# A change to a kernel

A Trainium2 kernel in raw Bass. Each change is traced through the code before it is run; then its result is given, and at the end why.

## The inputs

From the reference program:

~~~python
D_MODEL = 1024
BATCH = 1
SEQ = 256
DEPTH = 2
DEC_BATCH = 8
DEC_SEQ = 1
PAST_LEN = 256
PAGE_SIZE = 128
N_A_LAYERS = DEPTH // 2
N_B_LAYERS = DEPTH - N_A_LAYERS
N_DENSE = (DEPTH + 1) // 2
N_MOE = DEPTH // 2
GLA_HEADS = 4
GLA_KEY_DIM = D_MODEL // 2
GLA_VAL_DIM = D_MODEL
GLA_DK = GLA_KEY_DIM // GLA_HEADS
GLA_DV = GLA_VAL_DIM // GLA_HEADS
GLA_GATE_RANK = 16
GLA_GATE_NORM = 16.0
GLA_CHUNK = 64
GLA_IN_DIM = 2 * GLA_KEY_DIM + 2 * GLA_VAL_DIM + GLA_GATE_RANK
SB_HEADS = 16
SB_HEAD_DIM = D_MODEL // SB_HEADS
SB_QBLOCK = 128
SB_BIAS_INIT = -7.0
D_FF = 2816
N_EXPERTS = 8
TOP_K = 2
D_FF_EXPERT = 3584
EPS = 1e-6
kernel_name = "yoco_gla_stickbreaking_adaln_decoder_step"
~~~

The reference program's inputs, by name, type and shape:

~~~text
x_prompt: float32 [1, 256, 1024]
x_sample: float32 [8, 1, 1024]
cache_k: float32 [20, 128, 16, 64]
cache_v: float32 [20, 128, 16, 64]
state_gla: float32 [1, 8, 4, 128, 256]
page_table: int32 [8, 2]
c_prompt: float32 [1, 1024]
c_sample: float32 [8, 1024]
ada_w: float32 [2, 1024, 6144]
ada_b: float32 [2, 6144]
norm_mix: float32 [2, 1024]
norm_ffn: float32 [2, 1024]
gla_w_in: float32 [1, 1024, 3088]
gla_w_gate2: float32 [1, 16, 512]
gla_b_gate: float32 [1, 512]
gla_norm: float32 [1, 256]
gla_w_out: float32 [1, 1024, 1024]
kv_norm: float32 [1024]
kv_ada_w: float32 [1024, 2048]
kv_ada_b: float32 [2048]
kv_w: float32 [1024, 2048]
sb_w_q: float32 [1, 1024, 1024]
sb_b: float32 [1, 16]
sb_w_out: float32 [1, 1024, 1024]
ffn_w_gate_up: float32 [1, 1024, 5632]
ffn_w_down: float32 [1, 2816, 1024]
moe_w_router: float32 [1, 1024, 8]
moe_b_router: float32 [1, 8]
moe_w_gate_up: float32 [1, 8, 1024, 7168]
moe_w_down: float32 [1, 8, 3584, 1024]
final_norm: float32 [1024]
final_ada_w: float32 [1024, 2048]
final_ada_b: float32 [2048]
~~~

## The kernel

This version passes the check below. Parts that the changes do not touch are left out, as marked.

~~~python
from contextlib import ExitStack
import concourse.bass as bass
from concourse import mybir
ALU = mybir.AluOpType
ACT = mybir.ActivationFunctionType
AX = mybir.AxisListType
F32 = mybir.dt.float32
F32R = mybir.dt.float32r
U32 = mybir.dt.uint32
I32 = mybir.dt.int32
P = 128
D = 1024
# ... lines 13 to 96 left out
def build(nc, A, O, cap=CAP):
    y_prompt, y_sample, k_prompt, v_prompt, gla_prompt, k_sample, v_sample, gla_sample = O
    ctx = ExitStack()
    with ctx:
# ... lines 101 to 123 left out
        before = sb("before", [P, P])
# ... lines 125 to 133 left out
        psum = ctx.enter_context(nc.psum_tensor("psum", [P, 8 * 512], F32))
# ... lines 135 to 277 left out
        S = {}
# ... lines 279 to 281 left out
        named("consts", "c_zero", "small_loaded", "c_loaded", "x_loaded", "vec_turned", "vec_kept",
# ... lines 283 to 292 left out
              "kv_kept", "kv_stored", "qs_turned", "qs_kept", "q_stored", *(f"q_row{i}_loaded" for i in range(Q_ROWS)),
# ... lines 294 to 440 left out
        def _(eng):
# ... lines 442 to 514 left out
            eng.wait_ge(S["qs_kept"], 1)
# ... lines 516 to 533 left out
            eng.wait_ge(S["kv_kept"], 12)
# ... lines 535 to 584 left out
        def _(eng):
# ... lines 586 to 831 left out
            def turn_kv(i):
# ... lines 833 to 835 left out
                if i >= 2:
                    eng.wait_ge(S["kv_kept"], i - 1)
                for j in range(4):
                    last = eng.transpose(pb[6 + i % 2][0:n, j * P:(j + 1) * P], kvq[:, 4 * q + j, t * P:t * P + n], ident[:])
                last.then_inc(S["kv_turned"], 1)
            eng.wait_ge(S["kept_act"], empt[BLOCK_AT["sb_q", 7]][1])
            eng.wait_ge(S["ada_kept"], 22)
            for j in range(8):
                last = eng.transpose(pb[4 + j // 4][0:NB, (j % 4) * P:(j % 4 + 1) * P], kvq[:, 16 + j, TP:T], ident[:])
            last.then_inc(S["qs_turned"], 1)
            def behind_kv(i):
                if i in TURN_AFTER:
                    if TURN_AFTER[i] == 0:
                        eng.wait_ge(S["ada_kept"], 22)
                    turn_kv(TURN_AFTER[i])
            project("kv", 4, IN_KV, then=behind_kv)
            def z_products(g):
                if g >= 2:
                    eng.wait_ge(S["p_exp"], g - 1)
                to = [pb[2 * (g % 2) + a] for a in range(2)]
                heads = [slice(a * SD, (a + 1) * SD) for a in range(2)]
                for a in range(2):
                    eng.matmul(to[a][:, 0:384], sixty_fourth[:], bias_r[:, 2 * g + a:2 * g + a + 1].to_broadcast([P, 384]),
                               start=True, stop=False, skip_group_check=True)
                for a in range(2):
                    eng.matmul(to[a][:, 0:256].rearrange("p (s t) -> p s t", s=2), ident_r[:],
                               never[:].unsqueeze(1).to_broadcast([P, 2, P]), start=False, stop=False, skip_group_check=True)
                for n, (s, t) in enumerate(((0, 0), (1, 1), (0, 1))):
                    for a in range(2):
                        last = eng.matmul(to[a][:, n * P:(n + 1) * P], kvq[heads[a], g, s * P:(s + 1) * P],
                                          kvq[heads[a], 16 + g, t * P:(t + 1) * P], start=False, stop=True,
                                          skip_group_check=True)
                last.then_inc(S["z_done"], 1)
            def later_sums(g):
                eng.wait_ge(S["l_ready"], g + 1)
                lg = l_buf[:, g % 2, :, :]
                for a in range(2):
                    eng.matmul(pb[2 * (g % 2) + a][:, 0:384], neg_after[:], lg[:, a, :], start=False, stop=False,
                               skip_group_check=True)
                for a in range(2):
                    last = eng.matmul(pb[2 * (g % 2) + a][:, 256:384], neg_ones[:], lg[:, a, P:2 * P], start=False, stop=True,
                                      skip_group_check=True)
                last.then_inc(S["rc_done"], 1)
            def values(g):
                eng.wait_ge(S["p_exp"], g + 1)
                eng.wait_ge(S["hl_ready"], IN_SB_OUT * KC + g)
                pg = p_buf[:, g % 2, :, :]
                to = [pb[4][a * SD:(a + 1) * SD, 0:TP] for a in range(2)]
                v = [slice(D + (2 * g + a) * SD, D + (2 * g + a + 1) * SD) for a in range(2)]
                for n, (s, t) in enumerate(((0, 0), (0, 1), (1, 1))):
                    for a in range(2):
                        last = eng.matmul(to[a][:, t * P:(t + 1) * P], kvtok[:, s, v[a]], pg[:, a, (0, 2, 1)[n] * P:((0, 2, 1)[n] + 1) * P],
                                          start=s == 0, stop=s == t, skip_group_check=True)
                last.then_inc(S["pv_done"], 1)
            def values_s(i):
                landed(eng, "v_cache", i)
                if i == 0:
                    eng.wait_ge(S["exps_s"], 1)
                    eng.wait_ge(S["att_consts"], 4 + 2 * STRIPS)
                vt = slot("v_cache", i)
                for page in range(PAGES):
                    for g in range(STRIPS):
                        a, odd = g % 2, g // 2
                        lo = (odd * 2 + page) * D + a * 512
                        last = eng.matmul(pb[5][g * STRIP:(g + 1) * STRIP, :], zs[:, page, 2 * i + odd, :], vt[:, lo:lo + 512],
                                          start=page == 0, stop=page == PAGES - 1, skip_group_check=True)
                        if page == PAGES - 1:
                            last.then_inc(S["opv_done"], 1)
            def own_rows(i, done):
                eng.wait_ge(S["own_ready"], i + 1)
                eng.wait_ge(S["hl_ready"], IN_SB_OUT * KC + done)
                for j in range(4):
                    last = eng.matmul(rows_s.rearrange("p (a j) b -> p a j b", a=2)[:, :, j, 2 * i:2 * i + 2],
                                      own_v.rearrange("p h d -> p (h d)")[:, j * P:(j + 1) * P],
                                      sel_own.rearrange("p (a o) -> p a o", a=2), start=True, stop=True, skip_group_check=True)
                last.then_inc(S["os_done_all"], 1)
            eng.wait_ge(S["kept_act"], empt[BLOCK_AT["kv", 15]][1])
            eng.wait_ge(S["att_consts"], 4 + 2 * STRIPS)
            eng.wait_ge(S["bias_ready"], 2)
            G = SH // 2
            z_products(0)
# ... lines 917 to 929 stand in the diff
                    ada(4 * ADA_DURING[g], 4 * ADA_DURING[g] + 4, ends=g == G - 1)
                if g + 2 < G:
                    z_products(g + 2)
                if g == 1:
                    eng.wait_ge(S["l_s"], 1)
                    neg = pb[5][:, 0:P].rearrange("p (b h) -> p b h", b=NB), pb[5][:, P:2 * P].rearrange("p (b h) -> p b h", b=NB)
                    eng.matmul(neg[0], neg_after[:], ls[:, 0, :, :], start=True, stop=False, skip_group_check=True)
                    eng.matmul(neg[0], neg_ones[:], ls[:, 1, :, :], start=False, stop=True, skip_group_check=True)
                    eng.matmul(neg[1], neg_after[:], ls[:, 1, :, :], start=True, stop=True, skip_group_check=True).then_inc(S["rcs_done"], 1)
                if g in OWN_DURING:
                    values_s(OWN_DURING[g])
            own_rows(NB // 2 - 1, G)
            eng.wait_ge(S["os_lo"], 1)
            project("sb_out", 2, IN_SB_OUT)
            sum_squares(FFN1)
            eng.wait_ge(S["kept_dve"], empt[-1][1])
            eng.wait_ge(S["ada_kept"], 28)
            ada_whole(28)
            ada_whole(29)
            def turn_h(i):
                t, a = i // 2, i % 2
                if i >= 2:
                    eng.wait_ge(S["h_tok_kept"], i - 1)
                for j in range(4):
                    last = eng.transpose(pb[6 + i % 2][0:TOK[t], j * P:(j + 1) * P], h[:, 4 * a + j, t * P:t * P + TOK[t]], ident[:])
                last.then_inc(S["h_tok_turned"], 1)
            eng.wait_ge(S["hs_ready"], FFN1 + 1)
            for k in range(KC):
                eng.wait_ge(S["h_ready"], LONG_NO[FFN1] * KC + k + 1)
                last = eng.matmul(pb[4][0:NE, 0:T], w_router[:, k, :], h[:, k, :], start=k == 0, stop=k == KC - 1)
            last.then_inc(S["logits_done"], 1)
            ada_turn(28)
            ada_turn(29)
            eng.wait_ge(S["lg_kept"], 1)
            for t in range(TT):
                last = eng.transpose(pb[5][0:TOK[t], t * NE:(t + 1) * NE], lg8[:, t * P:t * P + TOK[t]], ident[0:NE, 0:NE])
            last.then_inc(S["lg_turned"], 1)
            for i in range(2 * TT):
                turn_h(i)
            eng.wait_ge(S["gates_ready"], 1)
            for t in range(TT):
                n = TOK[t]
                to = pb[5][0:n, t * NE:(t + 1) * NE]
                eng.matmul(to, before[0:n, 0:n], chosen[0:n, t, :], start=True, stop=t == 0)
                for s in range(t):
                    eng.matmul(to, ones[:, 0:n], chosen[:, s, :], start=False, stop=s == t - 1)
            for t in range(TT):
                n = TOK[t]
                last = eng.matmul(pb[5][:, TT * NE:(TT + 1) * NE], ones[0:n, :], chosen[0:n, t, :], start=t == 0, stop=t == 2)
            last.then_inc(S["count_done"], 1)
            ada_whole(30)
            def find(e, bank):
                for t in range(TT):
                    last = eng.matmul(bank[:, 2 * e:2 * e + 2], picks[0:TOK[t], e * TT + t, :], token_r[0:TOK[t], t, :],
                                      start=t == 0, stop=t == TT - 1)
                return last
            eng.wait_ge(S["rows_placed"], 1)
            find(0, pb[4]).then_inc(S["rows_found"], 1)
            ada_whole(31)
            ada_turn(30)
            for lo, hi, value in ((1, 4, 3), (4, NE, 4)):
                eng.wait_ge(S["rows_placed"], value)
                for e in range(lo, hi):
                    last = find(e, pb[3])
            last.then_inc(S["rows_found"], 1)
            ada_turn(31)
            eng.wait_ge(S["most_ready"], 1)
            busiest = eng.value_load(most[0:1, 0:1], min_val=0, max_val=T)
            with eng.If(busiest <= cap):
                eng.wait_ge(S["last_gains"], 1)
                for n, row in enumerate((mod[:, GATE[FFN1]:GATE[FFN1] + KC, 0], gain[:, FINAL, :, 0],
                                         mod[:, SHIFT[FINAL]:SHIFT[FINAL] + KC, 0])):
                    last = eng.transpose(pb[2][0:KC, n * P:(n + 1) * P], row, ident[:])
                last.then_inc(S["once_turned"], 1)
                def turn_rows():
                    for a in range(2):
                        for k in range(4):
                            last = eng.transpose(pb[7 - 3 * a][:, k * CAP:(k + 1) * CAP], xe_rows[:, (4 * a + k) * P:(4 * a + k + 1) * P],
                                                 ident[:])
                        last.then_inc(S["xe_turned"], 1)
# ... lines 1010 to 1125 left out
        def _(eng):
# ... lines 1127 to 1253 left out
                    eng.activation(*factors[i - 11], ACT.Exp, scale=1.0 / 16.0).then_inc(S["exps_ready"], 1)
                got = block("gla_in", i)
                if i < 4:
                    ins = eng.activation(big[:, i, :], got, ACT.Copy, scale=float(DK) ** -0.5)
                else:
                    ins = eng.copy(big[:, i, :], got)
                ins.then_inc(S["kept_act"], 1)
                if i in (18, 21):
                    keep_v(i // 20)
                if i == 22:
                    eng.wait_ge(S["kvs_turned"], 1)
                    eng.copy(rows_kv, pb[7][:, 0:3 * P]).then_inc(S["kvs_kept"], 1)
            def scale_o(t):
                eng.wait_ge(S["o_done"], t + 1)
                got = [pb[4 + 2 * t + g // 2][:, (g % 2) * DV:(g % 2 + 1) * DV] for g in range(GH)]
                for g in range(GH):
                    last = eng.activation(o_tok[:, t, g * DV:(g + 1) * DV], got[g], ACT.Square, accum_out=ss_o[:, t * GH + g:t * GH + g + 1])
                link(last)
                root = ss_o[:, t * GH:(t + 1) * GH]
                eng.activation(root, root, ACT.Sqrt, bias=tiny[:], scale=1.0 / DV).then_inc(S["o_root"], 1)
                eng.wait_ge(S["o_rstd"], t + 1)
                for g in range(GH):
                    last = eng.activation(o_tok[:, t, g * DV:(g + 1) * DV], got[g], ACT.Copy, scale=ss_o[:, t * GH + g:t * GH + g + 1])
                last.then_inc(S["o_scaled"], 1)
            ada(16, 28)
            eng.preload_act_table_set("sqrt_and_others")
            scale_o(0)
            ada(28, 32)
            scale_o(1)
            eng.activation(big[:, 16:24, :], big[:, 16:24, :], ACT.Silu).then_inc(S["out_gates"], 1)
            eng.preload_act_table_set("sqrt_and_others")
            by_half = lambda v, t: v[:, :, t * P:(t + 1) * P]
            for b in range(NB):
                ada(32 + 4 * b, 36 + 4 * b)
                if b in (4, 6):
                    t = b // 6
                    eng.wait_ge(S["o_gated"], 2 * t + 2)
                    eng.copy(by_half(hh, t), by_half(h, t)).then_inc(S["o_hi"], 1)
            ada_copy(15)
            eng.wait_ge(S["os_done"], STRIPS * NB)
            root = ss_o[:, 2 * GH:2 * GH + 1]
            link(eng.activation(o_s, pb[4][:, 0:DV], ACT.Square, accum_out=root))
            eng.activation(root, root, ACT.Sqrt, bias=tiny[:], scale=1.0 / DV).then_inc(S["o_root"], 1)
            eng.wait_ge(S["o_rstd"], 3)
            eng.activation(o_s, pb[4][:, 0:DV], ACT.Copy, scale=root).then_inc(S["os_scaled"], 1)
            eng.wait_ge(S["o_gated"], 6)
            eng.copy(hh[:, :, TP:T], h[:, :, TP:T]).then_inc(S["hh_ready"], KC)
            first_splits("gla_out")
            split_during("gla_out", 2)
            norm(FFN0, after=(S["kept_dve"], empt[BLOCK_AT["gla_out", 7]][1]))
            for i in range(S0):
                eng.wait_ge(S[f"s0_stored{i}"], 16 * len(range(i, NB, S0)))
            eng.wait_ge(S["state_stored"], 16)
            for i in range(FFC + 1):
                if i < FFC:
                    if i % 2 == 0 and i // 2 in BESIDE_UP:
                        ada_copy(BESIDE_UP[i // 2])
                    got = block("ffn_up", 2 * i)
                    if i >= 2:
                        eng.wait_ge(S["kept_dve"], empt[BLOCK_AT["ffn_up", 2 * i - 4]][1])
                    eng.activation(silu_a[:, i % 2, :], got, ACT.Silu).then_inc(S["silu_done"], 1)
                    split(UNIT_AT["ffn_up", i // 2] + i % 2 * 2 + 1 + AHEAD)
                if i >= 1:
                    eng.wait_ge(S["kept_dve"], empt[BLOCK_AT["ffn_up", 2 * i - 2]][1])
                    eng.copy(act_hi[:, i - 1, :], act32[:, (i - 1) % 2, :]).then_inc(S["act_hi_ready"], 1)
            split_during("ffn_down", 6)
            norm(MIX1, after=(S["kept_dve"], empt[BLOCK_AT["ffn_down", 7]][1]))
            eng.wait_ge(S["att_consts"], 4 + 2 * STRIPS)
            for i in range(8):
                eng.activation(kvq[:, 16 + i, :], block("sb_q", i), ACT.Copy, scale=float(SD) ** -0.5).then_inc(S["kept_act"], 1)
            norm(KV)
            eng.wait_ge(S["qs_turned"], 1)
            eng.copy(qs_tok[:, 0:512], pb[4][0:NB, :])
            eng.copy(qs_tok[:, 512:D], pb[5][0:NB, :]).then_inc(S["qs_kept"], 1)
            def keep_kv(i):
                t, q = TURNS[i]
                eng.wait_ge(S["kv_turned"], i + 1)
                eng.copy(kvtok[0:TOK[t], t, q * 512:(q + 1) * 512], pb[6 + i % 2][0:TOK[t], :]).then_inc(S["kv_kept"], 1)
            for i in range(16):
                eng.copy(kvq[:, i, :], block("kv", i)).then_inc(S["kept_act"], 1)
# ... lines 1334 to 1341 stand in the diff
                if g >= 2:
                    eng.wait_ge(S["rc_done"], g - 1)
                lg = l_buf[:, g % 2, :, :]
                link(eng.activation(lg, z_banks(g), ACT.Abs))
# ... lines 1346 to 1352 stand in the diff
                    eng.wait_ge(S["rc_done"], g + 1)
                    if g >= 2:
                        eng.wait_ge(S["pv_done"], g - 1)
                    eng.activation(p_buf[:, g % 2, :, :], z_banks(g), ACT.Exp).then_inc(S["p_exp"], 1)
                if g >= 1:
                    eng.wait_ge(S["pv_done"], g)
                    eng.copy(hh[:, g - 1, 0:TP], pb[4][:, 0:TP]).then_inc(S["hh_ready"], 1)
                if g in ADA_DURING:
                    ada(4 * ADA_DURING[g], 4 * ADA_DURING[g] + 4, ends=g == G - 1)
                if g == 1:
                    eng.wait_ge(S["abs_s"], 1)
                    link(eng.activation(ls, ls, ACT.Exp, scale=-1.0))
                    eng.activation(ls, ls, ACT.Ln, bias=1.0).then_inc(S["soft_s"], 1)
                if g == 2:
                    eng.wait_ge(S["args_s"], 1)
                    eng.activation(zs[:, :, :, 0:SH], zs[:, :, :, 0:SH], ACT.Exp).then_inc(S["exps_s"], 1)
                if g + 2 < G:
                    soft(g + 2)
            eng.wait_ge(S["os_done_all"], NB // 2)
            eng.copy(hh[:, :, TP:T], rows_s).then_inc(S["os_hi"], 1)
            first_splits("sb_out")
            split_during("sb_out", 2)
            norm(FFN1, splits=False, after=(S["kept_dve"], empt[-1][1]), during=(112, 120))
            ada_copy(29)
            eng.wait_ge(S["logits_done"], 1)
            eng.copy(lg8[:], pb[4][0:NE, 0:T]).then_inc(S["lg_kept"], 1)
            def keep_h_tok(i):
                t, a = i // 2, i % 2
                eng.wait_ge(S["h_tok_turned"], i + 1)
                eng.copy(h_tok[0:TOK[t], t, a * 512:(a + 1) * 512], pb[6 + i % 2][0:TOK[t], :]).then_inc(S["h_tok_kept"], 1)
            def send_rows(t):
                eng.wait_ge(S["h_tok_kept"], 2 * t + 2)
                eng.dma_start(h_rows[t * P:t * P + TOK[t], :], h_tok[0:TOK[t], t, :]).then_inc(S["h_rows_sent"], 16)
            for i in range(2 * TT):
                keep_h_tok(i)
                if i in (2, 4):
                    send_rows(i // 2 - 1)
            send_rows(2)
            eng.preload_act_table_set("natural_log_exp_and_others")
            ada_copy(30)
            eng.wait_ge(S["gates_exp"], 1)
            eng.activation(e2[:, 0:TT], e2[:, 0:TT], ACT.Exp).then_inc(S["gates_exp_done"], 1)
            ada_copy(31)
            eng.preload_act_table_set("silu_and_others")
            eng.wait_ge(S["most_ready"], 1)
            busiest = eng.value_load(most[0:1, 0:1], min_val=0, max_val=T)
            with eng.If(busiest <= cap):
                def keep_gathered(done):
                    for a in range(2):
                        eng.wait_ge(S["xe_turned"], done + (a + 1))
                        eng.copy(xe_hi[:, 4 * a:4 * a + 4, :],
                                 pb[7 - 3 * a].rearrange("p (k c) -> p k c", k=4)).then_inc(S["xe_hi_ready"], 1)
                eng.wait_ge(S["once_turned"], 1)
                eng.copy(last_kept, pb[2][0:KC, 0:3 * P]).then_inc(S["once_kept"], 1)
                eng.wait_ge(S["once_kept"], 1)
                eng.dma_start(last_rows.rearrange("n (k p) -> k n p", p=P),
                              last_kept.rearrange("k (n p) -> k n p", n=3)).then_inc(S["last_sent"], 16)
                keep_gathered(0)
                with eng.Fori(0, NE) as it:
                    for j in range(4 * PER_E):
                        n = NU + j
                        if j % 4 == 0:
                            expert_landed(eng, it, j // 4)
                        eng.wait_ge(S["unit_used"], it * (4 * PER_E) + (n - UNITS + 1))
                        kind = "up" if j < 56 else "down"
                        eng.copy(unit(w_hi, kind, n), quarter(ring[(BASE + j // 4) % RING], kind, j % 4)).then_inc(S["hi_ready"], 1)
                        if j == UNITS - 1:
                            eng.wait_ge(S["y_kept_free"], it + 1)
                            eng.copy(y_e[:], psum[:, 5 * 512:7 * 512]).then_inc(S["y_e_kept"], 1)
                        if j % 8 == 7 and j < 56:
                            p = j // 8
                            if p >= 1:
                                eng.wait_ge(S["gate_up_kept"], it * 7 + p)
                            eng.activation(silu_e[:], pb[2 * (p % 2)], ACT.Silu).then_inc(S["e_silu"], 1)
                        if j % 8 == 7 and 15 <= j <= 63:
                            p = (j - 15) // 8
                            eng.wait_ge(S["turned"], it * 7 + (p + 1))
                            eng.copy(at_hi[:, 4 * p:4 * p + 4, :], pb[4 if p % 2 == 0 else 7]
                                     .rearrange("p (k c) -> p k c", k=4)).then_inc(S["at_hi_ready"], 1)
                        if j == SPLIT_ROWS_AT:
# ... lines 1433 to 2016 left out
~~~

## The check

Each version is built for the chip and then run in the instruction-level simulator with its race detector on. The run must end, and the outputs must be finite and agree with the reference within bounds. A version can fail by a data race, a semaphore race, a deadlock, NaN or inf, wrong values, a read of memory that it has not written, or a refusal by the build. The simulator fills memory that was never written with NaN and refuses most reads of bytes that still belong to an earlier tile.

## Change 1, to the kernel above

~~~diff
--- before.py
+++ after.py
@@ -917,13 +917,14 @@
             z_products(1)
             for i in range(9, 12):
                 turn_kv(i)
-            eng.wait_ge(S["kv_kept"], 12)
-            eng.wait_ge(S["qs_kept"], 1)
             for g in range(G + 1):
                 if g < G:
                     later_sums(g)
                 if g in OWN_DURING and OWN_DURING[g] >= 1:
                     own_rows(OWN_DURING[g] - 1, g - 1)
+                if g == 0:
+                    eng.wait_ge(S["kv_kept"], 12)
+                    eng.wait_ge(S["qs_kept"], 1)
                 if g >= 1:
                     values(g - 1)
                 if g in ADA_DURING:
@@ -1334,8 +1335,6 @@
                 if i - 1 in TURN_AFTER:
                     keep_kv(TURN_AFTER[i - 1])
             eng.preload_act_table_set("natural_log_exp_and_others")
-            for i in range(8, 12):
-                keep_kv(i)
             z_banks = lambda g: psum[:, 2 * (g % 2) * 512:(2 * (g % 2) + 2) * 512].rearrange("p (a c) -> p a c", a=2)[:, :, 0:384]
             def soft(g):
                 eng.wait_ge(S["z_done"], g + 1)
@@ -1346,7 +1345,10 @@
                 link(eng.activation(lg, lg, ACT.Exp, scale=-1.0))
                 eng.activation(lg, lg, ACT.Ln, bias=1.0).then_inc(S["soft_ready"], 1)
             G = SH // 2
+            keep_kv(8)
             soft(0)
+            for i in range(9, 12):
+                keep_kv(i)
             soft(1)
             for g in range(G + 1):
                 if g < G:
~~~

### Trace

1. Hunks in order.
   - Hunk 1 (tensor queue): the waits `kv_kept` >= 12 and `qs_kept` >= 1 move from before the `g` loop into its trip 0, after `later_sums(0)` and the `own_rows` branch, before `values` and `ada`. Banks concerned: 4 to 7.
   - Hunk 2 (scalar queue): the loop `keep_kv(8..11)` leaves its place before `z_banks`.
   - Hunk 3 (scalar queue): new order `keep_kv(8)`, `soft(0)`, `keep_kv(9..11)`, `soft(1)`. Touched: `kvtok`, banks 6 and 7, `kv_turned`, `kv_kept`, `z_done`, `l_buf`, `soft_ready`.

2. Does the new scalar order close a cycle with the turns? The tensor queue runs `z_products(0)`, `z_products(1)`, `turn_kv(9)`, `turn_kv(10)`, `turn_kv(11)`. `z_products` waits on `p_exp` only `if g >= 2`, so `z_done` reaches 2 without `keep_kv(8)` or anything after it on the scalar queue. `turn_kv(i)` waits `kv_kept` >= i-1: 8, 9, 10. The explicit turns start at 9, so turn 8 came from `behind_kv`. `keep_kv(8)` needs `kv_turned` 9, met before `z_products(0)`, and makes `kv_kept` 9. `soft(0)` needs `z_done` 1, also met. `keep_kv(9)` needs `kv_turned` 10; turn 9 needed only 8 keeps. Turn 10 needed keep 8. Turn 11 needs `kv_kept` 10, from keep 9. `keep_kv(11)` makes 12, and `soft(1)` finds `z_done` 2. Every wait points to work issued earlier.

3. Can trip 0 stall? `later_sums(0)` waits `l_ready` >= 1, which follows `soft_ready` 1 from `soft(0)`. The vector code making `l_ready` is left out. Even if it wanted `kv_kept` 12 first, keeps 9 to 11 depend on turns already issued ahead of `later_sums(0)`. The moved wait then needs keep 11, which waits on no `rc_done`. `p_exp` for g=0 needs `rc_done` 1, already signalled ahead of the moved waits. `z_products(2)` comes after that and waits `p_exp` 1. No cycle appears.

4. Which accesses did the old early waits protect, and do any now run ahead? `later_sums(0)` writes `pb[0]` and `pb[1]`, and reads `neg_after`, `neg_ones` and `l_buf`. It touches neither `kvtok` nor banks 4 to 7. During it, the scalar queue may read bank 7 or 6 in `keep_kv(9..11)`, or banks 2 and 3 in `soft(1)`. All are different banks. The reads of banks 0 and 1 by `soft(0)` finish before `soft_ready`, because the `Abs` result is linked into the Exp and Ln.

5. Could `own_rows` run in trip 0 ahead of the waits? It requires `OWN_DURING[0] >= 1`; the dictionary is left out. Its argument would be `done = -1`. Also, `values_s(0)` waits `exps_s` 1, which the scalar queue gives only in trip 2, after `rc_done` waits for g=0, 1 and 2. Stripe 0 in tensor trip 0 would hang the passing code, and stripes at or above 1 follow stripe 0. So trip 0 has no `own_rows`.

6. First readers of `kvtok`: `values(0)` in trip 1, behind the trip 0 wait for 12. Bank 4 is first overwritten there and bank 5 by `neg` in trip 1, both after `qs_kept` 1. Any `ada` in trip 0 also stands behind both waits. Middle and last trips inherit these waits from queue order.

7. Do turns 9 to 11 collide with the earlier `soft(0)`? They write banks 7, 6, 7 and read `kvq` and `ident`; `soft(0)` reads columns 0:384 of banks 0 and 1 and writes `l_buf[:, 0]`. `turn_kv(10)` overwrites bank 6 only after keep 8, and `turn_kv(11)` overwrites bank 7 only after keep 9. If `l_buf` reused older storage, the turns lost from its ordering read only `kvq` and `ident`. The Trainium skill's TensorE page says matmuls complete in program order, so `z_done` 1 also covers every earlier tensor read.

8. Does any other queue lose order through `rc_done`? Printed waits on it are scalar ones, and the scalar queue performs the keeps itself. The stores wait directly on `kv_kept` 12 and `qs_kept` 1. `kv_kept` is incremented in `keep_kv` only, in index order 8, 9, 10, 11 as before, so values keep their meaning.

9. Operands and tables: no instruction changes form. The natural-log/exp set is preloaded first, and the Trainium skill's ScalarE page says copy sits in every set, so interleaved copies give the same values. `G` and `z_banks` are defined before use.

10. Weighing: the riskiest new access is `later_sums(0)` running beside the bank 6 and 7 keeps. It is closed by its targets `pb[2 * (g % 2) + a]`, banks 0 and 1, while the first `kvtok` read stays behind `eng.wait_ge(S["kv_kept"], 12)`. The remaining doubt lies in unseen vector code. The forecast is a pass.

Verdict before the run: it passes the check (chance of passing: 91 in 100).

### Result

The version passed the check.

## Why change 1 passed

A near version failed with a data race:

~~~text
PsumBankConflict: PSUM bank conflict (core 0): PE WRITE(psum) and the earlier Activation READ(psum) both use PSUM bank 6, partitions 0-31, and nothing orders them: the earlier instruction is Activation instruction #373 and engine PE is only synchronized with Activation instructions through #372.
Prior Instruction I-8523 : ACT TensorCopy wait:S[kv_turned]>=11 out=[dt.float32@work3_set+3584:[[13008, 128], [1, 512]]] in=[dt.float32@psum_set+3072:[[4096, 128], [1, 512]]]  update:S[kv_kept]++1
[cut]
~~~

From that version to this one:

~~~diff
--- before.py
+++ after.py
@@ -923,5 +923,5 @@
                 if g in OWN_DURING and OWN_DURING[g] >= 1:
                     own_rows(OWN_DURING[g] - 1, g - 1)
-                if g == 1:
+                if g == 0:
                     eng.wait_ge(S["kv_kept"], 12)
                     eng.wait_ge(S["qs_kept"], 1)
~~~

The easiest place to break was trip 0 of the tensor queue, where the moved waits must precede any write to banks 6 and 7. In this version `if g == 0:` puts `eng.wait_ge(S["kv_kept"], 12)` ahead of `values` and of the `ada` call. Before it come only `later_sums(0)`, which writes banks 0 and 1, and at most `own_rows`.

The near version had `if g == 1:`, so trip 0 ran with no such wait. Its message names the reader: `wait:S[kv_turned]>=11`, input offset 3072. 3072 / 512 is bank 6, and i + 1 = 11 gives i = 10, so the reader is `keep_kv(10)`. The tensor queue's last keep wait was `turn_kv(11)` with `kv_kept` >= 10, which covers keeps 0 to 9. That fits "synchronized with Activation instructions through #372" against #373.

The writer is not named. It is likely `ada` in trip 0, since `z_products(2)` writes banks 0 and 1 and first waits on `p_exp`; the body of `ada` is left out. The rule comes from the message and from the Trainium skill's PSUM page: two engines may not touch one bank and quadrant unordered.

On a chip. No chip run of this version is shown, and a pass in the simulator leaves that open.

The trace in hindsight. The forecast was right. Step 6 decided it: "Any `ada` in trip 0 also stands behind both waits", which is the order the near version lacked. Steps 2 and 7 count correctly: turn 11 waits for 10 keeps, so keeps 10 and 11 remain uncovered until the wait for 12. Step 10 chose `later_sums(0)` as the riskiest access, while the near run points to a trip 0 write of bank 6, likely `ada`. Step 5 rested on the left-out `OWN_DURING`, and step 3 on left-out vector code. The pass settles in the simulator that this order neither hangs nor conflicts.

To carry over. When a wait for PSUM evacuation is moved later on the tensor queue, list every tensor write to those banks, helper calls included, between the last partial wait and the new place, and count which keeps the partial wait leaves uncovered.
